# A change to a kernel

A Trainium2 kernel in Tile. Each change is traced through the code before it is run; then its result is given, and at the end why.

## The inputs

From the reference program:

~~~python
D_MODEL = 2048
BATCH = 1
SEQ = 256
DEPTH = 2
CHUNK = 64
Q_BLOCK = 128
HEAD_DIM = 128
EPS = 1e-6
A_HEADS = 6
A_DIM = A_HEADS * HEAD_DIM
B_HEADS = 6
B_Q_LORA = 512
B_KV_LORA = 256
B_NOPE = 128
B_ROPE = 64
B_V = 128
B_DIM = B_HEADS * B_V
ROPE_THETA = 10000.0
C_HEADS = 4
C_QK = 64
C_V = 2 * C_QK
C_DIM = C_HEADS * C_V
REL_BUCKETS = 32
REL_MAX_DIST = 128
D_MIX = A_DIM + B_DIM + C_DIM
IN_SIZES = (A_DIM, A_DIM, A_DIM, A_HEADS, A_DIM,
            B_Q_LORA, B_KV_LORA, B_ROPE, B_DIM,
            2 * C_HEADS * C_QK, 2 * C_HEADS * C_QK, C_DIM, C_DIM)
IN_OFFSETS = tuple(int(v) for v in np.cumsum(IN_SIZES)[:-1])
N_IN = int(sum(IN_SIZES))
kernel_name = "hybrid_fox_mla_diff_stream_encoder"
_drawn_inputs = setup_inputs
def setup_inputs(seed: int = 0) -> dict:
    key = jax.random.key(seed)
    ks = jax.random.split(key, 20)
    nrm = lambda k, shape, s: jax.random.normal(k, shape, jnp.float32) * s
    return {
        "x": nrm(ks[0], (BATCH, SEQ, D_MODEL), 1.0),
        "norm_g": 1.0 + nrm(ks[1], (DEPTH, D_MODEL), 0.02),
        "w_in": nrm(ks[2], (DEPTH, D_MODEL, N_IN), D_MODEL ** -0.5),
        "b_forget": jax.random.uniform(ks[3], (DEPTH, A_HEADS), jnp.float32, 1.0, 4.0),
        "mla_q_norm_g": 1.0 + nrm(ks[4], (DEPTH, B_Q_LORA), 0.02),
        "w_uq": nrm(ks[5], (DEPTH, B_Q_LORA, B_HEADS * (B_NOPE + B_ROPE)), B_Q_LORA ** -0.5),
        "mla_kv_norm_g": 1.0 + nrm(ks[6], (DEPTH, B_KV_LORA), 0.02),
        "w_ukv": nrm(ks[7], (DEPTH, B_KV_LORA, B_HEADS * (B_NOPE + B_V)), B_KV_LORA ** -0.5),
        "lambda_q1": nrm(ks[8], (DEPTH, C_QK), 0.1),
        "lambda_k1": nrm(ks[9], (DEPTH, C_QK), 0.1),
        "lambda_q2": nrm(ks[10], (DEPTH, C_QK), 0.1),
        "lambda_k2": nrm(ks[11], (DEPTH, C_QK), 0.1),
        "diff_subln_g": 1.0 + nrm(ks[12], (DEPTH, C_V), 0.02),
        "rel_bias": nrm(ks[13], (REL_BUCKETS, C_HEADS), 0.5),
        "w_out": nrm(ks[14], (DEPTH, D_MIX, D_MODEL), D_MIX ** -0.5),
        "final_norm_g": 1.0 + nrm(ks[15], (D_MODEL,), 0.02),
    }
def setup_inputs(seed=0):
    import zlib
    import numpy as np
    out = dict(_drawn_inputs(seed))
    spreads = {}
    factors = {'norm_g': 3.759,
     'mla_q_norm_g': 8.0,
     'mla_kv_norm_g': 8.0,
     'lambda_q1': 5.182,
     'lambda_k1': 2.682,
     'lambda_q2': 3.393,
     'lambda_k2': 4.754,
     'diff_subln_g': 8.0,
     'final_norm_g': 2.745}
    for name, (base, spread) in spreads.items():
        noise = np.random.default_rng([zlib.crc32(name.encode()), seed]).standard_normal(out[name].shape)
        drawn = base * np.exp(spread * noise) if base else spread * noise
        out[name] = __import__('jax').numpy.asarray(drawn.astype(out[name].dtype))
    for name, factor in factors.items():
        out[name] = (out[name] * factor).astype(out[name].dtype)
    return out
~~~

## The kernel

This version passes the check below.

~~~python
import math
from contextlib import ExitStack
import numpy as np
import concourse.bass as bass
import concourse.tile as tile
from concourse import mybir
from concourse._compat import with_exitstack
F32 = mybir.dt.float32
F32R = mybir.dt.float32r
I32 = mybir.dt.int32
AF = mybir.ActivationFunctionType
ALU = mybir.AluOpType
P = 128
D = 2048
S = 256
L = 2
KC = D // P
EPS = 1e-6
NA, NB, NC = 6, 6, 4
QL, KVL, ROPE = 512, 256, 64
SCALE_A = 1.0 / math.sqrt(128)
SCALE_B = 1.0 / math.sqrt(192)
SCALE_C = 1.0 / math.sqrt(64)
BIG = 1.0e30
FLT_BIG = 3.0e38
LAM_INIT = [0.8 - 0.6 * math.exp(-0.3 * l) for l in range(L)]
OFF = {}
_o = 0
for _n, _s in (("aq", 768), ("ak", 768), ("av", 768), ("af", 6), ("ag", 768), ("cq", QL), ("ckv", KVL),
               ("kr", ROPE), ("bg", 768), ("dq", 512), ("dk", 512), ("dv", 512), ("dg", 512)):
    OFF[_n] = _o
    _o += _s
NAT = {"n0": 384 + 6 + ROPE, "n1": 384, "n2": 512}
def layer_slots():
    t = ["n0"]
    t += [f"cq{i}" for i in range(4)] + [f"ckv{i}" for i in range(2)]
    for h in range(3):
        t += [f"aq{h}", f"ak{h}", f"ag{h}"]
    t += ["n1"]
    for h in range(3, 6):
        t += [f"aq{h}", f"ak{h}"] + ([f"ag{h}"] if h < 5 else ["n2", "ag5", "uqr"])
    for h in range(4):
        t += [f"dq{h}", f"dk{h}"] + ([f"dg{h}"] if h < 1 else [])
    for h in range(6):
        t += [f"uqk{h}"] + ([f"uv{h}"] if h % 2 == 0 else []) + [f"bg{h}"]
    t += ["dg1", "dg2", "dg3"]
    t += [f"wo{i}" for i in range(KC)]
    return t
def parts_of(name):
    if name in NAT:
        return [2 * NAT[name]] * 8
    if name == "uqr":
        return [2 * 384] * 2
    if name.startswith("uqk"):
        return [768]
    if name.startswith("uv"):
        return [512]
    return [1024] * 2
SLOTS = [(l, n) for l in range(L) for n in layer_slots()]
PARTS = []
_off = 0
for _l, _n in SLOTS:
    for _w in parts_of(_n):
        PARTS.append((_off, _w))
        _off += P * _w
WTOT = _off
MAXW = max(w for _, w in PARTS)
MIXED = [("a", h) for h in range(6)] + [("d", 0)] + [("b", h) for h in range(4)] + [
    ("d", 1), ("d", 2), ("b", 4), ("b", 5), ("d", 3)]
BLK = ((0, slice(0, 128)), (1, slice(128, 384)))
G0, GF, GQ, GKV, GS, NCOL = 0, 32, 48, 56, 60, 62
CMA, CMB, CID, CTR, CCO, CSI, NCST = 0, 128, 384, 512, 768, 896, 1024
@with_exitstack
def trunk(ctx: ExitStack, tc: tile.TileContext, xT, ws, cols, rows, relw, csts, oneh, out):
    nc = tc.nc
    PSUM = bass.MemoryType.PSUM
    const = ctx.enter_context(tc.tile_pool(name="const", bufs=1))
    wp = ctx.enter_context(tc.tile_pool(name="wp", bufs=1))
    ap_ = ctx.enter_context(tc.tile_pool(name="act", bufs=1))
    tp = ctx.enter_context(tc.tile_pool(name="tmp", bufs=2))
    dr = ctx.enter_context(tc.tile_pool(name="dr", bufs=1, space=bass.MemoryType.DRAM))
    pj = ctx.enter_context(tc.tile_pool(name="pj", bufs=3, space=PSUM))
    pss = ctx.enter_context(tc.tile_pool(name="pss", bufs=2, space=PSUM))
    pst = ctx.enter_context(tc.tile_pool(name="pst", bufs=1, space=PSUM))
    pso = ctx.enter_context(tc.tile_pool(name="pso", bufs=1, space=PSUM))
    psm = ctx.enter_context(tc.tile_pool(name="psm", bufs=1, space=PSUM))
    ctx.enter_context(tc.manual_schedule())
    V, A, G, T = nc.vector, nc.scalar, nc.gpsimd, nc.tensor
    RB, HB = 4, 5
    raw_t, half_t = {}, {}
    st = {"load": 0, "split": 0}
    def load_to(r):
        while st["load"] <= min(r, len(PARTS) - 1):
            i = st["load"]
            off, w = PARTS[i]
            t = wp.tile([P, MAXW], F32, tag="raw", name=f"raw{i}", bufs=RB)
            src = ws[off:off + P * w].rearrange("(p f) -> p f", p=P)
            n = 2 if i == 0 else 1
            for j in range(n):
                if i < 8:
                    load_start(i, j, n)
                c = slice(j * w // n, (j + 1) * w // n)
                nc.sync.dma_start(out=t[:, c], in_=src[:, c])
            raw_t[i] = t
            st["load"] += 1
    def split_to(j):
        while st["split"] <= min(j, len(PARTS) - 1):
            i = st["split"]
            w = PARTS[i][1]
            load_to(i)
            hi = wp.tile([P, MAXW], F32R, tag="whi", name=f"whi{i}", bufs=HB)
            lo = wp.tile([P, MAXW], F32R, tag="wlo", name=f"wlo{i}", bufs=HB)
            src = raw_t.pop(i)[:, :w]
            n = 2 if i == 0 else 1
            for j in range(n):
                if i < 8:
                    split_start(i, j, n)
                c = slice(j * w // n, (j + 1) * w // n)
                A.activation(hi[:, c], src[:, c], AF.Copy)
                V.tensor_tensor(out=lo[:, c], in0=src[:, c], in1=hi[:, c].bitcast(F32), op=ALU.subtract)
            half_t[i] = (hi, lo)
            load_to(i + RB)
            st["split"] += 1
    x0 = []
    def load_start(i, j, n):
        if i % 2 == 0 and j == 0:
            x0.append(ap_.tile([P, 4, S], F32, tag="v", name=f"x0_{i // 2}", bufs=3))
        c = slice(2 * (i % 2) + j, 2 * (i % 2) + j + 2 // n)
        nc.sync.dma_start(out=x0[-1][:, c, :], in_=xT[i // 2].rearrange("p (c t) -> p c t", c=4)[:, c, :])
    def split_start(i, j, n):
        for c in range(2 * i + j, 2 * i + j + 2 // n):
            xc = x0[i // 2][:, c % 4, :]
            X_now.chunk_hi(c, xc)
            X_now.chunk_lo(c, xc)
            X_now.square(c, xc, G, c % 2 == 1)
        if i == 3:
            G.dma_start(out=cst, in_=csts)
            G.dma_start(out=rowt, in_=rows[:, :2 * NA].to_broadcast([P, 2 * NA]))
        elif i == 7:
            G.dma_start(out=relt, in_=relw)
            G.dma_start(out=onet, in_=oneh)
    clock = [0]
    tasks = []
    def later(dt, fn):
        tasks.append((clock[0] + dt, fn))
    def tick(most=3):
        clock[0] += 1
        done = 0
        i = 0
        while i < len(tasks) and done < most:
            if tasks[i][0] <= clock[0]:
                fn = tasks.pop(i)[1]
                fn()
                done += 1
            else:
                i += 1
    nexth = [0]
    def take():
        j = nexth[0]
        nexth[0] += 1
        split_to(j)
        return half_t.pop(j)
    def after():
        split_to(nexth[0] - 1 + HB - 1)
        tick()
    colt = const.tile([P, NCOL], F32, name="colt")
    cst = const.tile([P, NCST], F32, name="cst")
    rowt = const.tile([P, 2 * NA], F32, name="rowt")
    relt = const.tile([32, NC], F32, name="relt")
    onet = ap_.tile([32, 512], F32, tag="rb", name="onet")
    lamc = const.tile([P, L], F32, name="lamc")
    A.dma_start(out=colt, in_=cols)
    epst = const.tile([P, 1], F32, name="epst")
    V.memset(epst, EPS)
    warm = tp.tile([P, 1], F32, tag="nm0", name="warm")
    V.memset(warm, 0.0)
    A.activation(warm, warm, AF.Exp)
    maskA, maskB = cst[:, CMA:CMA + 128], cst[:, CMB:CMB + 256]
    ident, tri = cst[:, CID:CID + P], cst[:, CTR:CTR + 256]
    ones = cst[:, CTR + 128:CTR + 256]
    one = cst[:, CTR + 128:CTR + 129]
    cosF = cst[:, CCO:CCO + 128].rearrange("p (q e) -> p q e", q=2)
    sinF = cst[:, CSI:CSI + 128].rearrange("p (q e) -> p q e", q=2)
    x1d = dr.tile([KC // 4, P, 1024], F32, name="x1d")
    cumd = dr.tile([NA, S], F32, name="cumd")
    reld = dr.tile([NC, P, 512], F32, name="reld")
    def load_x(l, g, eng):
        t = ap_.tile([P, 4, S], F32, tag="v", name=f"xg{l}_{g}", bufs=3)
        src = xT[g] if l == 0 else x1d[g]
        eng.dma_start(out=t, in_=src.rearrange("p (c t) -> p c t", c=4))
        return t
    def newton(y, u, v):
        V.scalar_tensor_tensor(out=u, in0=y, scalar=-0.5, in1=y, op0=ALU.mult, op1=ALU.mult)
        V.tensor_tensor(out=u, in0=u, in1=v, op=ALU.mult)
        V.scalar_tensor_tensor(out=y, in0=u, scalar=1.5, in1=y, op0=ALU.add, op1=ALU.mult)
    def rsqrt(v, n, name, eng=V):
        y = tp.tile([P, n], F32, tag="rsy", name=f"y_{name}")
        u = tp.tile([P, n], F32, tag="rsu", name=f"u_{name}")
        V.tensor_scalar(out=y.bitcast(I32), in0=v.bitcast(I32), scalar1=-0.5, scalar2=1597463007.0,
                        op0=ALU.mult, op1=ALU.add)
        for _ in range(3 if eng is V else 0):
            newton(y, u, v)
        for _ in range(0 if eng is V else 3):
            eng.tensor_tensor(out=u, in0=y, in1=y, op=ALU.mult)
            eng.tensor_tensor(out=u, in0=u, in1=v, op=ALU.mult)
            eng.tensor_scalar(out=u, in0=u, scalar1=-0.5, scalar2=1.5, op0=ALU.mult, op1=ALU.add)
            eng.tensor_tensor(out=y, in0=y, in1=u, op=ALU.mult)
        return y
    class X:
        def __init__(self, l):
            self.l = l
            self.h = ap_.tile([P, KC, 2, S], F32R, tag="h", name=f"h{l}")
            self.sq = ap_.tile([P, S], F32, tag="sqx", name=f"sqx{l}")
        def square(self, c, xc, eng, act=False):
            if c == 0:
                eng.tensor_tensor(out=self.sq, in0=xc, in1=xc, op=ALU.mult)
            else:
                t = tp.tile([P, S], F32, tag="sqt", name=f"sqt{self.l}_{c}")
                if act:
                    A.activation(t, xc, AF.Square)
                else:
                    eng.tensor_tensor(out=t, in0=xc, in1=xc, op=ALU.mult)
                eng.tensor_tensor(out=self.sq, in0=self.sq, in1=t, op=ALU.add)
        def chunk_hi(self, c, xc):
            A.activation(self.h[:, c, 0, :], xc, AF.Copy, scale=self.g(c))
        def chunk_lo(self, c, xc):
            V.scalar_tensor_tensor(out=self.h[:, c, 1, :], in0=xc, scalar=self.g(c),
                                   in1=self.h[:, c, 0, :].bitcast(F32), op0=ALU.mult, op1=ALU.subtract)
        def g(self, c):
            return colt[:, G0 + 16 * self.l + c:G0 + 16 * self.l + c + 1]
    def sums(dst, sq):
        for q in range(2):
            T.matmul(dst[:, q:q + 1], lhsT=sq[:, q * P:(q + 1) * P], rhs=one, start=True, stop=True)
    def spread(dst, col):
        n = col.shape[1]
        for q in range(n):
            T.matmul(dst[:, q * P:(q + 1) * P], lhsT=col[:, q:q + 1].to_broadcast([P, P]), rhs=ident,
                     start=True, stop=True)
    X_now = X(0)
    load_to(RB - 1)
    def rel_task():
        p = psm.tile([P, 512], F32, tag="psm", name="ps_rel")
        T.matmul(p[:NC, :], lhsT=relt, rhs=onet, start=True, stop=True)
        t = ap_.tile([NC, 512], F32, tag="v", name="relrow", bufs=3)
        A.activation(t, p[:NC, :], AF.Copy, scale=-1.0)
        G.dma_start(out=reld, in_=t.unsqueeze(1).to_broadcast([NC, P, 512]))
    def lam_task():
        lamt = ap_.tile([P, 2 * 4 * 64], F32, tag="v", name="lamt", bufs=3)
        G.dma_start(out=lamt, in_=rows[:, 2 * NA:].to_broadcast([P, 2 * 4 * 64]))
        later(4, lambda: lam_go(lamt))
    def lam_go(lamt):
        lv = lamt.rearrange("p (l k e) -> p l k e", l=L, k=4)
        for l in range(L):
            pr = tp.tile([P, 2, 64], F32, tag="junk", name=f"lampr{l}", bufs=1)
            V.tensor_tensor(out=pr[:, 0, :], in0=lv[:, l, 0, :], in1=lv[:, l, 1, :], op=ALU.mult)
            V.tensor_tensor(out=pr[:, 1, :], in0=lv[:, l, 2, :], in1=lv[:, l, 3, :], op=ALU.mult)
            sm = tp.tile([P, 2], F32, tag="lamsm", name=f"lamsm{l}", bufs=1)
            V.reduce_sum(out=sm, in_=pr, axis=mybir.AxisListType.X)
            A.activation(sm, sm, AF.Exp)
            V.tensor_tensor(out=lamc[:, l:l + 1], in0=sm[:, 0:1], in1=sm[:, 1:2], op=ALU.subtract)
            V.tensor_scalar(out=lamc[:, l:l + 1], in0=lamc[:, l:l + 1], scalar1=LAM_INIT[l], scalar2=None,
                            op0=ALU.add)
    class Layer:
        def __init__(self, l, x):
            self.l, self.x = l, x
            self.n = f"L{l}"
            self.m = ap_.tile([P, KC, 2, S], F32R, tag="m2", name=f"m{l}")
            self.mixed = set()
            self.v, self.qk, self.bias, self.sg, self.ct = {}, {}, {}, {}, {}
        def stat(self):
            p = psm.tile([P, 512], F32, tag="psm", name=f"ps_st{self.n}")
            sums(p, self.x.sq)
            v = tp.tile([P, 2], F32, tag="rsv", name=f"v_x{self.n}")
            V.tensor_scalar(out=v, in0=p[:, 0:2], scalar1=1.0 / D, scalar2=EPS, op0=ALU.mult, op1=ALU.add)
            y = rsqrt(v, 2, f"x{self.n}")
            self.rs = ap_.tile([P, 2], F32, tag="rs", name=f"rs{self.n}")
            V.tensor_copy(out=self.rs, in_=y)
            self.rsb = ap_.tile([P, S], F32, tag="rsb", name=f"rsb{self.n}")
            def go():
                p2 = psm.tile([P, 512], F32, tag="psm", name=f"ps_sp{self.n}")
                spread(p2, self.rs)
                V.tensor_copy(out=self.rsb, in_=p2[:, :S])
            return go
        def feat(self, ps, k0, n, hi, lo, wcol, src, wide=True):
            act, kc = src
            for i in range(n):
                k = k0 + i
                w = slice(wcol + i * P, wcol + (i + 1) * P)
                first, last = k == 0, k == kc - 1
                if wide:
                    T.matmul(ps, lhsT=hi[:, w], rhs=act[:, k, :, :].rearrange("p s t -> p (s t)"), start=first,
                             stop=False)
                    T.matmul(ps[:, S:], lhsT=lo[:, w], rhs=act[:, k, 0, :], start=False, stop=last)
                else:
                    T.matmul(ps, lhsT=hi[:, w], rhs=act[:, k, 0, :], start=first, stop=False)
                    T.matmul(ps, lhsT=hi[:, w], rhs=act[:, k, 1, :], start=False, stop=False)
                    T.matmul(ps, lhsT=lo[:, w], rhs=act[:, k, 0, :], start=False, stop=last)
        def natural(self, pq, k0, n, hi, lo, width, src):
            act, kc = src
            for i in range(n):
                k = k0 + i
                w = slice(i * width, (i + 1) * width)
                for q in pq:
                    t = slice(q * P, (q + 1) * P)
                    T.matmul(pq[q][:, :width], lhsT=act[:, k, 0, t], rhs=hi[:, w], start=(k == 0), stop=False)
                    T.matmul(pq[q][:, :width], lhsT=act[:, k, 0, t], rhs=lo[:, w], start=False, stop=False)
                    T.matmul(pq[q][:, :width], lhsT=act[:, k, 1, t], rhs=hi[:, w], start=False, stop=(k == kc - 1))
        def run(self, name):
            src = (self.x.h, KC)
            if name in NAT:
                w = NAT[name]
                pool, tag = (pss, "pss") if name == "n0" else (pj, "pj")
                pq = {q: pool.tile([P, 512], F32, tag=tag, name=f"pj{self.n}{name}_{q}") for q in range(2)}
                for j in range(8):
                    hi, lo = take()
                    self.natural(pq, 2 * j, 2, hi, lo, w, src)
                    after()
                if name == "n0":
                    later(4, lambda: self.post_n0(pq))
                else:
                    getattr(self, "post_" + name)(pq)
            elif name == "uqr":
                pq = {q: pj.tile([P, 512], F32, tag="pj", name=f"pj{self.n}{name}_{q}") for q in range(2)}
                for j in range(2):
                    hi, lo = take()
                    self.natural(pq, 2 * j, 2, hi, lo, 384, self.cqs)
                    after()
                self.post_uqr(pq)
            elif name.startswith("uqk"):
                h = int(name[3:])
                hi, lo = take()
                ps = pj.tile([P, 512], F32, tag="pj", name=f"pj{self.n}uq{h}")
                self.feat(ps[:, :S], 0, 4, hi, lo, 0, self.cqs, False)
                self.feat(ps[:, S:], 0, 2, hi, lo, 512, self.ckvs, False)
                after()
                self.qk["b", h] = qk = ap_.tile([P, 2 * S], F32, tag="qk", name=f"qk{self.n}b{h}", bufs=2)
                V.tensor_tensor(out=qk, in0=ps, in1=self.rb, op=ALU.mult)
                later(1, lambda: self.split("b", h, 2))
            elif name.startswith("uv"):
                h = int(name[2:])
                hi, lo = take()
                ps = pj.tile([P, 512], F32, tag="pj", name=f"pj{self.n}uv{h}")
                for q in range(2):
                    self.natural({q: ps[:, q * S:(q + 1) * S]}, 0, 2, hi, lo, 2 * P, self.ckvs)
                after()
                t = ap_.tile([P, 2, 2 * P], F32, tag="v", name=f"v{self.n}b{h}", bufs=3)
                for q in range(2):
                    A.activation(t[:, q, :], ps[:, q * S:(q + 1) * S], AF.Copy, scale=self.rkv[:, q:q + 1])
                self.v["b", h], self.v["b", h + 1] = (t, 0), (t, 1)
            else:
                ps = pj.tile([P, 512], F32, tag="pj", name=f"pj{self.n}{name}")
                wo = name.startswith("wo")
                if wo:
                    src = (self.m, KC)
                wide = (self.l, name) != (L - 1, f"wo{KC - 1}")
                for j in range(2):
                    while wo and not self.mixed.issuperset(range(8 * j + 8)):
                        tick(4)
                    hi, lo = take()
                    self.feat(ps if wide else ps[:, :S], 8 * j, 8, hi, lo, 0, src, wide)
                    after()
                kind = name.rstrip("0123456789")
                getattr(self, "post_" + kind)(int(name[len(kind):]), ps)
        def whole(self, ps):
            t = tp.tile([P, S], F32, tag="half", name=f"t{self.n}{ps.name}")
            A.activation(t, ps[:, S:], AF.Copy)
            V.tensor_tensor(out=t, in0=ps[:, :S], in1=t, op=ALU.add)
            return t
        def post_v(self, pq, grp, h0, n, rs):
            t = ap_.tile([P, 2, n * P], F32, tag="v", name=f"v{self.n}{grp}{h0}", bufs=3)
            for q in range(2):
                A.activation(t[:, q, :], pq[q][:, :n * P], AF.Copy, scale=rs[:, q:q + 1])
            for i in range(n):
                self.v[grp, h0 + i] = (t, i)
        def post_n0(self, pq):
            n, l = self.n, self.l
            z = tp.tile([P, 2, NA], F32, tag="fz", name=f"fz{n}", bufs=1)
            for q in range(2):
                V.scalar_tensor_tensor(out=z[:, q, :], in0=pq[q][:, 384:390], scalar=self.rs[:, q:q + 1],
                                       in1=rowt[:, NA * l:NA * (l + 1)], op0=ALU.mult, op1=ALU.add)
            kx = tp.tile([P, 2, ROPE], F32, tag="gt", name=f"kx{n}", bufs=1)
            self.post_v(pq, "a", 0, 3, self.rs)
            for q in range(2):
                A.activation(kx[:, q, :], pq[q][:, 390:454], AF.Copy, scale=self.rs[:, q:q + 1])
            e = tp.tile([P, 2, NA], F32, tag="fe", name=f"fe{n}", bufs=1)
            lf = tp.tile([P, 2, NA], F32, tag="lf", name=f"lf{n}", bufs=1)
            V.scalar_tensor_tensor(out=e, in0=z, scalar=-1.0, in1=z, op0=ALU.mult, op1=ALU.max)
            def logs():
                A.activation(e, e, AF.Exp, scale=-1.0)
                A.activation(e, e, AF.Ln, bias=1.0)
                later(1, lambda: V.scalar_tensor_tensor(out=lf, in0=z, scalar=0.0, in1=e, op0=ALU.min,
                                                        op1=ALU.subtract))
                later(3, cums)
            kp = tp.tile([P, 2, 192], F32, tag="qb", name=f"kp{n}", bufs=1)
            G.memset(kp, 0.0)
            b = tp.tile([P, 2, ROPE], F32, tag="junk", name=f"kb{n}", bufs=1)
            G.tensor_tensor(out=b[:, :, 0:32], in0=kx[:, :, 32:64], in1=sinF[:, :, 0:32], op=ALU.mult)
            G.tensor_tensor(out=b[:, :, 32:64], in0=kx[:, :, 0:32], in1=sinF[:, :, 32:64], op=ALU.mult)
            G.tensor_tensor(out=kx, in0=kx, in1=cosF, op=ALU.mult)
            G.tensor_tensor(out=kp[:, :, 64:128], in0=kx, in1=b, op=ALU.add)
            def cums():
                p = psm.tile([P, 512], F32, tag="psm", name=f"ps_cum{n}")
                T.matmul(p[:NA, 0:S], lhsT=lf[:, 0, :], rhs=tri, start=True, stop=False)
                T.matmul(p[:NA, P:S], lhsT=lf[:, 1, :], rhs=tri[:, 0:P], start=False, stop=True)
                c = tp.tile([NA, S], F32, tag="m", name=f"cumr{n}")
                V.tensor_copy(out=c, in_=p[:NA, 0:S])
                G.dma_start(out=cumd, in_=c)
                self.cum_rows(0)
                later(2, cumq)
            def cumq():
                p = psm.tile([P, 512], F32, tag="psm", name=f"ps_cuq{n}")
                T.matmul(p[:, 0:NA], lhsT=tri[:, 0:P], rhs=lf[:, 0, :], start=True, stop=True)
                T.matmul(p[:, NA:2 * NA], lhsT=ones, rhs=lf[:, 0, :], start=True, stop=False)
                T.matmul(p[:, NA:2 * NA], lhsT=tri[:, 0:P], rhs=lf[:, 1, :], start=False, stop=True)
                self.cumq = ap_.tile([P, 2, NA], F32, tag="cumq", name=f"cumq{n}")
                V.tensor_copy(out=self.cumq.rearrange("p q h -> p (q h)"), in_=p[:, 0:2 * NA])
            def keyT():
                p = psm.tile([P, 512], F32, tag="psm", name=f"ps_krT{n}")
                for q in range(2):
                    T.transpose(p[:, q * P:(q + 1) * P], kp[:, q, 64:192], ident)
                    T.transpose(p[:, S + q * P:S + (q + 1) * P], kp[:, q, 0:128], ident)
                p = p.rearrange("p (a t) -> p a t", a=2)
                self.krT = ap_.tile([P, 2, P], F32, tag="krT", name=f"krT{n}")
                self.krh = ap_.tile([P, 2, S], F32R, tag="krh", name=f"krh{n}")
                self.krl = ap_.tile([P, 2, S], F32R, tag="krl", name=f"krl{n}")
                A.activation(self.krT, p[:, :, 0:P], AF.Copy)
                A.activation(self.krh, p, AF.Copy)
                V.tensor_tensor(out=self.krl, in0=p, in1=self.krh.bitcast(F32), op=ALU.subtract)
            later(2, logs)
            later(6, keyT)
        def cum_rows(self, h):
            self.cumb = ap_.tile([P, 3, S], F32, tag="big", name=f"cumb{self.n}{h}")
            G.dma_start(out=self.cumb, in_=cumd[h:h + 3].unsqueeze(0).to_broadcast([P, 3, S]))
        def post_n1(self, pq):
            self.post_v(pq, "a", 3, 3, self.rs)
        def post_n2(self, pq):
            self.post_v(pq, "d", 0, 4, self.rs)
        def post_q(self, grp, h, ps, scale):
            self.qk[grp, h] = qk = ap_.tile([P, 2 * S], F32, tag="qk", name=f"qk{self.n}{grp}{h}", bufs=2)
            V.scalar_tensor_tensor(out=qk[:, :S], in0=self.whole(ps), scalar=-scale, in1=self.rsb,
                                   op0=ALU.mult, op1=ALU.mult)
        def post_k(self, grp, h, ps):
            V.tensor_tensor(out=self.qk[grp, h][:, S:], in0=self.whole(ps), in1=self.rsb, op=ALU.mult)
            later(1, lambda: self.split(grp, h, 1))
        def split(self, grp, h, dt):
            qk = self.qk.pop((grp, h))
            hi = ap_.tile([P, 384], F32R, tag="qkhi", name=f"qkhi{self.n}{grp}{h}", bufs=2)
            lo = ap_.tile([P, 384], F32R, tag="qklo", name=f"qklo{self.n}{grp}{h}", bufs=2)
            A.activation(hi, qk[:, P:], AF.Copy)
            V.tensor_tensor(out=lo, in0=qk[:, P:], in1=hi.bitcast(F32), op=ALU.subtract)
            later(dt, lambda: self.scores(grp, h, qk, hi, lo))
        def post_aq(self, h, ps):
            later(1, lambda: self.decay(h))
            self.post_q("a", h, ps, SCALE_A)
        def post_ak(self, h, ps):
            self.post_k("a", h, ps)
        def relative(self, h):
            self.bias["d", h] = b = tp.tile([P, 384], F32, tag="dec", name=f"rel{self.n}{h}")
            base = reld[:]
            for c0, n, first in ((0, 128, 255), (128, 256, 127)):
                G.dma_start(out=b[:, c0:c0 + n],
                            in_=bass.AP(base.tensor, base.offset + h * P * 512 + first, [[511, P], [1, n]]))
            G.memset(b[0:64, 64:128], BIG)
            G.memset(b[0:64, 320:384], BIG)
        def post_dq(self, h, ps):
            self.relative(h)
            self.post_q("d", h, ps, SCALE_C)
        def post_dk(self, h, ps):
            self.post_k("d", h, ps)
        def gate(self, grp, h, ps):
            g = tp.tile([P, S], F32, tag="g", name=f"g{self.n}{grp}{h}")
            V.tensor_tensor(out=g, in0=self.whole(ps), in1=self.rsb, op=ALU.mult)
            def curve():
                t = tp.tile([P, S], F32, tag="gt", name=f"gt{self.n}{grp}{h}", bufs=1)
                A.activation(t, g, AF.Tanh, scale=0.5)
                later(1, lambda: go(t))
            def go(t):
                s = ap_.tile([P, S], F32, tag="sg", name=f"sg{self.n}{grp}{h}", bufs=3)
                V.scalar_tensor_tensor(out=s, in0=t, scalar=1.0, in1=g, op0=ALU.add, op1=ALU.mult)
                self.sg[grp, h] = s
                if grp == "d":
                    self.join(h)
            later(1, curve)
        def post_ag(self, h, ps):
            self.gate("a", h, ps)
        def post_bg(self, h, ps):
            self.gate("b", h, ps)
        def post_dg(self, h, ps):
            self.gate("d", h, ps)
        def join(self, h):
            if h in self.ct and ("d", h) in self.sg:
                self.mix(MIXED.index(("d", h)), self.ct.pop(h), 0.5 * (1.0 - LAM_INIT[self.l]), self.sg.pop(("d", h)))
        def mix(self, c, o, scale, s):
            m = tp.tile([P, S], F32, tag="m", name=f"m{self.n}{c}")
            V.scalar_tensor_tensor(out=m, in0=o, scalar=scale, in1=s, op0=ALU.mult, op1=ALU.mult)
            def split():
                A.activation(self.m[:, c, 0, :], m, AF.Copy)
                G.tensor_tensor(out=self.m[:, c, 1, :], in0=m, in1=self.m[:, c, 0, :].bitcast(F32),
                                op=ALU.subtract)
                self.mixed.add(c)
            later(1, split)
        def latent(self, i, ps, first, last, name, gcol):
            if i == 0:
                h = ap_.tile([P, 4 if name == "cq" else 2, 2, S], F32R, tag=name, name=f"{name}{self.n}")
                sq = ap_.tile([P, S], F32, tag="sqx" if name == "cq" else "ckvsq", name=f"{name}sq{self.n}")
                self.lat = getattr(self, "lat", {})
                self.lat[name] = (h, sq)
            h, sq = self.lat[name]
            t = tp.tile([P, S], F32, tag="g", name=f"lt{self.n}{name}{i}")
            V.tensor_tensor(out=t, in0=self.whole(ps), in1=self.rsb, op=ALU.mult)
            g = colt[:, gcol + i:gcol + i + 1]
            later(1, lambda: A.activation(h[:, i, 0, :], t, AF.Copy, scale=g))
            later(2, lambda: V.scalar_tensor_tensor(out=h[:, i, 1, :], in0=t, scalar=g,
                                                    in1=h[:, i, 0, :].bitcast(F32), op0=ALU.mult, op1=ALU.subtract))
            if i == 0:
                G.tensor_tensor(out=sq, in0=t, in1=t, op=ALU.mult)
            else:
                u = tp.tile([P, S], F32, tag="sqt", name=f"ls{self.n}{name}{i}")
                G.tensor_tensor(out=u, in0=t, in1=t, op=ALU.mult)
                G.tensor_tensor(out=sq, in0=sq, in1=u, op=ALU.add)
        def post_cq(self, i, ps):
            self.latent(i, ps, i == 0, i == 3, "cq", GQ + 4 * self.l)
        def post_ckv(self, i, ps):
            self.latent(i, ps, i == 0, i == 1, "ckv", GKV + 2 * self.l)
            if i == 1:
                self.cqs, self.ckvs = (self.lat["cq"][0], 4), (self.lat["ckv"][0], 2)
                later(6, self.latstat)
        def latstat(self):
            n = self.n
            p = psm.tile([P, 512], F32, tag="psm", name=f"ps_ls{n}")
            sums(p[:, 0:2], self.lat["cq"][1])
            sums(p[:, 2:4], self.lat["ckv"][1])
            v = tp.tile([P, 4], F32, tag="rsv4", name=f"v_l{n}", bufs=1)
            V.tensor_scalar(out=v[:, 0:2], in0=p[:, 0:2], scalar1=1.0 / QL, scalar2=EPS, op0=ALU.mult, op1=ALU.add)
            V.tensor_scalar(out=v[:, 2:4], in0=p[:, 2:4], scalar1=1.0 / KVL, scalar2=EPS, op0=ALU.mult, op1=ALU.add)
            y = rsqrt(v, 4, f"l{n}")
            self.rl = ap_.tile([P, 4], F32, tag="rl", name=f"rl{n}")
            V.tensor_scalar(out=self.rl[:, 0:2], in0=y[:, 0:2], scalar1=-SCALE_B, scalar2=None, op0=ALU.mult)
            V.tensor_copy(out=self.rl[:, 2:4], in_=y[:, 2:4])
            self.rqs, self.rkv = self.rl[:, 0:2], self.rl[:, 2:4]
            def go():
                p2 = psm.tile([P, 512], F32, tag="psm", name=f"ps_lb{n}")
                spread(p2, self.rl)
                self.rb = ap_.tile([P, 2 * S], F32, tag="rb", name=f"rb{n}")
                A.activation(self.rb, p2, AF.Copy)
            later(2, go)
        def post_uqr(self, pq):
            n = self.n
            self.qrT = ap_.tile([P, 3, P], F32, tag="big", name=f"qrT{n}")
            self.qrh = ap_.tile([P, 3, P], F32R, tag="qrh", name=f"qrh{n}")
            self.qrl = ap_.tile([P, 3, P], F32R, tag="qrl", name=f"qrl{n}")
            for q in range(2):
                qx = tp.tile([P, NB, ROPE], F32, tag="s1", name=f"qx{n}{q}")
                A.activation(qx.rearrange("p h e -> p (h e)"), pq[q][:, :384], AF.Copy, scale=self.rqs[:, q:q + 1])
                b = tp.tile([P, NB, ROPE], F32, tag="qb", name=f"qb{n}{q}", bufs=1)
                G.tensor_tensor(out=b[:, :, 0:32], in0=qx[:, :, 32:64],
                                in1=sinF[:, q, 0:32].unsqueeze(1).to_broadcast([P, NB, 32]), op=ALU.mult)
                G.tensor_tensor(out=b[:, :, 32:64], in0=qx[:, :, 0:32],
                                in1=sinF[:, q, 32:64].unsqueeze(1).to_broadcast([P, NB, 32]), op=ALU.mult)
                G.tensor_tensor(out=qx, in0=qx, in1=cosF[:, q, :].unsqueeze(1).to_broadcast([P, NB, ROPE]),
                                op=ALU.mult)
                G.tensor_tensor(out=qx, in0=qx, in1=b, op=ALU.add)
                def go(q=q, qx=qx):
                    p = psm.tile([P, 512], F32, tag="psm", name=f"ps_qr{n}{q}")
                    for i in range(3):
                        T.transpose(p[:, i * P:(i + 1) * P], qx[:, 2 * i:2 * i + 2, :].rearrange("p h e -> p (h e)"),
                                    ident)
                    p = p[:, :384].rearrange("p (i t) -> p i t", i=3)
                    A.activation(self.qrh if q else self.qrT, p, AF.Copy)
                    if q:
                        V.tensor_tensor(out=self.qrl, in0=p, in1=self.qrh.bitcast(F32), op=ALU.subtract)
                later(4 + q, go)
        def decay(self, h):
            self.bias["a", h] = b = tp.tile([P, 384], F32, tag="dec", name=f"dec{self.n}{h}")
            cq = [self.cumq[:, t, h:h + 1] for t in range(2)]
            rows = self.cumb[:, h % 3, :]
            for o, t, k in ((0, 0, 0), (256, 1, 128)):
                V.scalar_tensor_tensor(out=b[:, o:o + P], in0=rows[:, k:k + P], scalar=cq[t], in1=maskA,
                                       op0=ALU.subtract, op1=ALU.add)
            V.tensor_scalar(out=b[:, P:2 * P], in0=rows[:, 0:P], scalar1=cq[1], scalar2=None, op0=ALU.subtract)
            if h == 2:
                self.cum_rows(3)
        def scores(self, grp, h, qk, hi, lo):
            n = f"{self.n}{grp}{h}"
            rows = [slice(0, 64), slice(64, 128)] if grp == "d" else [slice(0, P)]
            if grp == "b":
                bias = (maskB[:, P:], maskB)
            else:
                b = self.bias.pop((grp, h))
                bias = [b[:, c] for _, c in BLK]
            ss, ms = [], []
            for i, r in enumerate(rows):
                ps = pss.tile([P, 512], F32, tag="pss", name=f"pss{n}_{i}")
                prods = [(0, qk[r, 0:P], qk[r, S:S + P])]
                for a, b in ((hi, hi), (hi, lo), (lo, hi)):
                    prods.append((1, a[r, 0:P], b[r, P:384]))
                if grp == "b":
                    prods.insert(1, (0, self.qrT[:, h // 2, :], self.krT[:, h % 2, :]))
                    for a, b in ((self.qrh, self.krh), (self.qrh, self.krl), (self.qrl, self.krh)):
                        prods.append((1, a[:, h // 2, :], b[:, h % 2, :]))
                for j, (t, a, b) in enumerate(prods):
                    T.matmul(ps[:, BLK[t][1]], lhsT=a, rhs=b, start=(j == 0 or prods[j - 1][0] != t),
                             stop=(j + 1 == len(prods) or prods[j + 1][0] != t))
                s = tp.tile([P, 384], F32, tag=f"s{i}", name=f"s{n}_{i}")
                m = tp.tile([P, 2], F32, tag=f"nm{i}", name=f"nm{n}_{i}")
                for t, c in BLK:
                    V.tensor_tensor_reduce(out=s[:, c], in0=ps[:, c], in1=bias[t], scale=1.0, scalar=FLT_BIG,
                                           op0=ALU.add, op1=ALU.min, accum_out=m[:, t:t + 1])
                ss.append(s)
                ms.append(m)
            later(1, lambda: self.exps(grp, h, ss, ms))
        def exps(self, grp, h, ss, ms):
            e = tp.tile([P, 4], F32, tag="es", name=f"es{self.n}{grp}{h}")
            for i, (s, m) in enumerate(zip(ss, ms)):
                for t, c in BLK:
                    A.activation(s[:, c], s[:, c], AF.Exp, bias=m[:, t:t + 1], scale=-1.0,
                                 accum_out=e[:, 2 * i + t:2 * i + t + 1])
            later(1, lambda: self.norms(grp, h, ss, e))
        def norms(self, grp, h, ss, e):
            n = 2 * len(ss)
            r = tp.tile([P, 4], F32, tag="r", name=f"r{self.n}{grp}{h}")
            V.reciprocal(out=r[:, :n], in_=e[:, :n])
            s = ss[0]
            if grp == "d":
                s2 = ss[1]
                V.tensor_scalar(out=r[:, 2:4], in0=r[:, 2:4], scalar1=lamc[:, self.l:self.l + 1], scalar2=None,
                                op0=ALU.mult)
                for t, c in BLK:
                    V.tensor_scalar(out=s2[:, c], in0=s2[:, c], scalar1=r[:, 2 + t:3 + t], scalar2=None, op0=ALU.mult)
            for t, c in BLK:
                if grp == "d":
                    V.scalar_tensor_tensor(out=s[:, c], in0=s[:, c], scalar=r[:, t:t + 1], in1=s2[:, c],
                                           op0=ALU.mult, op1=ALU.subtract)
                else:
                    V.tensor_scalar(out=s[:, c], in0=s[:, c], scalar1=r[:, t:t + 1], scalar2=None, op0=ALU.mult)
            later(2, lambda: self.turn(grp, h, s))
        def turn(self, grp, h, s):
            n = f"{self.n}{grp}{h}"
            p = pst.tile([P, 512], F32, tag="pst", name=f"pst{n}")
            for i in range(3):
                T.transpose(p[:, i * P:(i + 1) * P], s[:, i * P:(i + 1) * P], ident)
            w = tp.tile([P, 384], F32, tag="w", name=f"w{n}")
            A.activation(w, p[:, :384], AF.Copy)
            later(2, lambda: self.values(grp, h, w))
        def values(self, grp, h, w):
            n = f"{self.n}{grp}{h}"
            if grp != "d" and (grp, h) not in self.sg:
                return later(1, lambda: self.values(grp, h, w))
            vt, i = self.v.pop((grp, h))
            v0, v1 = vt[:, 0, i * P:(i + 1) * P], vt[:, 1, i * P:(i + 1) * P]
            o = pso.tile([P, 512], F32, tag="pso", name=f"pso{n}")
            if grp != "d":
                T.matmul(o[:, 0:S], lhsT=v0, rhs=w[:, 0:S], start=True, stop=False)
                T.matmul(o[:, P:S], lhsT=v1, rhs=w[:, S:384], start=False, stop=True)
                self.mix(MIXED.index((grp, h)), o[:, 0:S], 0.5, self.sg.pop((grp, h)))
                return
            T.matmul(o[:, 0:P], lhsT=w[:, 0:P], rhs=v0, start=True, stop=True)
            T.matmul(o[:, P:S], lhsT=w[:, P:S], rhs=v0, start=True, stop=False)
            T.matmul(o[:, P:S], lhsT=w[:, S:384], rhs=v1, start=False, stop=True)
            if h == 0:
                self.ssd = ap_.tile([P, NC, 2], F32, tag="ssd", name=f"ssd{self.n}")
            c = ap_.tile([P, S], F32, tag="cn", name=f"cn{n}", bufs=2)
            A.activation(c, o[:, 0:S], AF.Copy)
            for t in range(2):
                j = tp.tile([P, P], F32, tag="junk", name=f"junk{n}{t}", bufs=1)
                A.activation(j, o[:, t * P:(t + 1) * P], AF.Square, accum_out=self.ssd[:, h, t:t + 1])
            def inverse():
                v = tp.tile([P, 2], F32, tag="rsv", name=f"v_d{n}")
                V.tensor_scalar(out=v, in0=self.ssd[:, h, :], scalar1=1.0 / 128, scalar2=EPS,
                                op0=ALU.mult, op1=ALU.add)
                y = rsqrt(v, 2, f"d{n}", G)
                later(2, lambda: scale(y))
            def scale(y):
                for t in range(2):
                    V.tensor_scalar(out=c[:, t * P:(t + 1) * P], in0=c[:, t * P:(t + 1) * P], scalar1=y[:, t:t + 1],
                                    scalar2=None, op0=ALU.mult)
                later(1, go)
            def go():
                p = psm.tile([P, 512], F32, tag="psm", name=f"psc{n}")
                for t in range(2):
                    T.transpose(p[:, t * P:(t + 1) * P], c[:, t * P:(t + 1) * P], ident)
                ct = ap_.tile([P, S], F32, tag="ct", name=f"ct{n}", bufs=4)
                A.activation(ct, p[:, 0:S], AF.Copy, scale=colt[:, GS + self.l:GS + self.l + 1])
                self.ct[h] = ct
                self.join(h)
            later(1, inverse)
        def begin_out(self):
            self.xg = {}
            if self.l + 1 < L:
                self.xn = X(self.l + 1)
            else:
                self.fin = ap_.tile([P, KC, S], F32, tag="h", name="fin")
                self.xn = None
                self.fsq = ap_.tile([P, S], F32, tag="sqx", name="fsq")
            for g in range(2):
                self.xg[g] = load_x(self.l, g, G)
        def post_wo(self, c, ps):
            g, i = divmod(c, 4)
            if i == 0 and g + 2 < 4:
                self.xg[g + 2] = load_x(self.l, g + 2, G)
            xc = self.xg[g][:, i, :]
            if self.xn is not None or c < KC - 1:
                V.tensor_tensor(out=xc, in0=self.whole(ps), in1=xc, op=ALU.add)
            else:
                V.tensor_tensor(out=xc, in0=ps[:, :S], in1=xc, op=ALU.add)
            if self.xn is not None:
                self.xn.square(c, xc, G)
                later(1, lambda: self.xn.chunk_hi(c, xc))
                later(2, lambda: self.xn.chunk_lo(c, xc))
                if i == 3:
                    G.dma_start(out=x1d[g].rearrange("p (c t) -> p c t", c=4), in_=self.xg[g])
            else:
                if c == 1:
                    t = tp.tile([P, 1], F32, tag="nm0", name="early")
                    A.activation(t, epst, AF.Sqrt)
                A.activation(self.fin[:, c, :], xc, AF.Copy, scale=colt[:, GF + c:GF + c + 1])
                if c == 0:
                    G.tensor_tensor(out=self.fsq, in0=xc, in1=xc, op=ALU.mult)
                    return
                t = tp.tile([P, S], F32, tag="sqt", name=f"fsq{c}")
                if c < KC - 1:
                    G.tensor_tensor(out=t, in0=xc, in1=xc, op=ALU.mult)
                    G.tensor_tensor(out=self.fsq, in0=self.fsq, in1=t, op=ALU.add)
                else:
                    V.tensor_tensor(out=t, in0=xc, in1=xc, op=ALU.mult)
                    self.fsq = (self.fsq, t)
        def finish(self):
            ps = [psm.tile([P, 512], F32, tag="psm", name="ps_fin0"), pso.tile([P, 512], F32, tag="pso", name="ps_fin1")]
            a, b = self.fsq
            for last, sq in ((False, a), (True, b)):
                for q in range(2):
                    T.matmul(ps[q][:, 0:1], lhsT=sq[:, q * P:(q + 1) * P], rhs=one, start=not last, stop=last)
            v = tp.tile([P, 2], F32, tag="rsv", name="v_fin")
            y = tp.tile([P, 2], F32, tag="rsy", name="y_fin")
            u = tp.tile([P, 2], F32, tag="rsu", name="u_fin")
            for q in range(2):
                A.activation(y[:, q:q + 1], ps[q][:, 0:1], AF.Sqrt, scale=1.0 / D, bias=epst)
                V.tensor_scalar(out=v[:, q:q + 1], in0=ps[q][:, 0:1], scalar1=1.0 / D, scalar2=EPS,
                                op0=ALU.mult, op1=ALU.add)
            V.reciprocal(out=y, in_=y)
            newton(y, u, v)
            rb = psm.tile([P, 512], F32, tag="psm", name="ps_finb")
            spread(rb, y)
            c = 0
            for g, n in enumerate((1, 2, 2, 2, 2, 2, 2, 3)):
                f = self.fin[:, c:c + n, :]
                V.tensor_tensor(out=f, in0=f, in1=rb[:, :S].unsqueeze(1).to_broadcast([P, n, S]), op=ALU.mult)
                (A if g % 2 else nc.sync).dma_start(out=out[c:c + n].rearrange("c p t -> p c t"), in_=f)
                c += n
    for l in range(L):
        lay = Layer(l, X_now)
        go = []
        later(9, lambda: go.append(lay.stat()))
        later(10, lambda: go.pop()())
        if l == 0:
            later(15, lam_task)
            later(21, rel_task)
        for name in layer_slots():
            if name == "wo0":
                lay.begin_out()
            lay.run(name)
        X_now = lay.xn
    lay.finish()
def _t5_buckets(rel):
    starts = np.array([8, 12, 16, 23, 32, 46, 64, 91])
    n = np.abs(rel)
    large = 7 + np.searchsorted(starts, n, side="right")
    return (rel > 0) * 16 + np.where(n < 8, n, large)
def _constants():
    f = np.float32
    c = np.zeros((P, NCST), f)
    p = np.arange(P)
    k1 = np.arange(128)
    k2 = np.arange(256)
    c[:, CMA:CMA + 128] = np.where(k1[None] > p[:, None], f(BIG), f(0))
    c[:, CMB + 128:CMB + 256] = np.where(k1[None] // 64 > p[:, None] // 64, f(BIG), f(0))
    c[:, CID:CID + 128] = np.eye(P, dtype=f)
    c[:, CTR:CTR + 256] = (k2[None] >= p[:, None])
    inv = (f(10000.0) ** (-np.arange(32, dtype=f) / f(32))).astype(f)
    for q in range(2):
        ang = (p + 128 * q).astype(f)[:, None] * inv[None]
        co, si = np.cos(ang).astype(f), np.sin(ang).astype(f)
        c[:, CCO + 64 * q:CCO + 64 * (q + 1)] = np.concatenate([co, co], 1)
        c[:, CSI + 64 * q:CSI + 64 * (q + 1)] = np.concatenate([-si, si], 1)
    one = np.zeros((32, 512), f)
    b = _t5_buckets(np.arange(511) - 255)
    one[b, np.arange(511)] = 1
    return c, one
def _pack(w_in, w_uq, w_ukv, w_out):
    def blocks(w, c0, n):
        return w[:, c0:c0 + n].reshape(-1, P, n).transpose(1, 0, 2)
    parts = []
    for l, name in SLOTS:
        wi, uq, ukv = w_in[l], w_uq[l], w_ukv[l]
        wo = w_out[l].reshape(KC, P, D)[[{"a": 0, "b": 6, "d": 12}[g] + h for g, h in MIXED]].reshape(D, D)
        if name == "n0":
            w = np.concatenate([blocks(wi, OFF["av"], 384), blocks(wi, OFF["af"], 6), blocks(wi, OFF["kr"], 64)], 2)
        elif name == "n1":
            w = blocks(wi, OFF["av"] + 384, 384)
        elif name == "n2":
            w = blocks(wi, OFF["dv"], 512)
        elif name == "uqr":
            w = uq.reshape(QL, NB, 192)[:, :, 128:].reshape(4, P, 384).transpose(1, 0, 2)
        elif name.startswith("uqk"):
            h = int(name[3:])
            w = np.concatenate([blocks(uq, 192 * h, 128).reshape(P, 512), blocks(ukv, 256 * h, 128).reshape(P, 256)], 1)
        elif name.startswith("uv"):
            h = int(name[2:])
            w = np.concatenate([blocks(ukv, 256 * i + 128, 128) for i in (h, h + 1)], 2)
        else:
            kind = name.rstrip("0123456789")
            i = int(name[len(kind):])
            w = blocks(wo, P * i, P) if kind == "wo" else blocks(wi, OFF[kind] + P * i, P)
        w = w.reshape(P, -1)
        at = 0
        for tot in parts_of(name):
            parts.append(w[:, at:at + tot].reshape(-1))
            at += tot
    return np.concatenate(parts)
def kernel(**inputs):
    import concourse.bacc as _bacc
    from concourse.bass_utils import run_bass_kernel_spmd as _run
    i = {k: np.asarray(v) for k, v in inputs.items()}
    def col(a, n):
        return a.reshape(-1, n, P).transpose(2, 0, 1).reshape(P, -1)
    cst, one = _constants()
    arrays = {
        "xT": np.ascontiguousarray(i["x"][0].T.reshape(4, 4, P, S).transpose(0, 2, 1, 3).reshape(4, P, 4 * S)),
        "ws": _pack(i["w_in"], i["w_uq"], i["w_ukv"], i["w_out"]),
        "cols": np.ascontiguousarray(np.concatenate([
            col(i["norm_g"], 16), col(i["final_norm_g"], 16), col(i["mla_q_norm_g"], 4), col(i["mla_kv_norm_g"], 2),
            col(i["diff_subln_g"], 1)], 1)),
        "rows": np.ascontiguousarray(np.concatenate([
            i["b_forget"].reshape(-1),
            np.stack([i["lambda_q1"], i["lambda_k1"], i["lambda_q2"], i["lambda_k2"]], 1).reshape(-1)])[None]),
        "relw": np.ascontiguousarray(i["rel_bias"]),
        "csts": cst,
        "oneh": one,
    }
    nc = _bacc.Bacc("TRN2", target_bir_lowering=False, num_devices=1)
    args = {n: nc.dram_tensor(f"in_{n}", a.shape, mybir.dt.from_np(a.dtype), kind="ExternalInput").ap()
            for n, a in arrays.items()}
    out = nc.dram_tensor("out_x", (KC, P, S), F32, kind="ExternalOutput").ap()
    with tile.TileContext(nc) as tc:
        trunk(tc, out=out, **args)
    r = _run(nc, [{f"in_{n}": a for n, a in arrays.items()}], core_ids=[0])
    y = r.results[0]["out_x"]
    return np.ascontiguousarray(y.reshape(D, S).T)[None]
~~~

## The check

Each version is built for the chip and then run in the instruction-level simulator with its race detector on. The run must end, and the outputs must be finite and agree with the reference within bounds. A version can fail by a data race, a semaphore race, a deadlock, NaN or inf, wrong values, a read of memory that it has not written, or a refusal by the build. The simulator fills memory that was never written with NaN and refuses most reads of bytes that still belong to an earlier tile. Tile gives a tile its slot at its first write; tiles of one tag take their slots in the order in which the code first writes them, while other ready work may be reordered; a deadlock over slots is found when the kernel is built.

## Change 1, to the kernel above

~~~diff
--- before.py
+++ after.py
@@ -118,21 +118,32 @@
                 c = slice(j * w // n, (j + 1) * w // n)
                 A.activation(hi[:, c], src[:, c], AF.Copy)
                 V.tensor_tensor(out=lo[:, c], in0=src[:, c], in1=hi[:, c].bitcast(F32), op=ALU.subtract)
+            if 5 <= i < 10:
+                square_start(i - 5)
             half_t[i] = (hi, lo)
             load_to(i + RB)
             st["split"] += 1
-    x0 = []
+    x0 = ap_.tile([P, KC, S], F32, tag="m2", name="x0")
     def load_start(i, j, n):
-        if i % 2 == 0 and j == 0:
-            x0.append(ap_.tile([P, 4, S], F32, tag="v", name=f"x0_{i // 2}", bufs=3))
         c = slice(2 * (i % 2) + j, 2 * (i % 2) + j + 2 // n)
-        nc.sync.dma_start(out=x0[-1][:, c, :], in_=xT[i // 2].rearrange("p (c t) -> p c t", c=4)[:, c, :])
+        nc.sync.dma_start(out=x0[:, 4 * (i // 2):4 * (i // 2) + 4, :][:, c, :],
+                          in_=xT[i // 2].rearrange("p (c t) -> p c t", c=4)[:, c, :])
+    def square_start(i):
+        q = [x0[:, 4 * j:4 * j + 4, :] for j in range(4)]
+        if i < 4:
+            A.activation(q[i], q[i], AF.Square)
+            if i % 2:
+                V.tensor_tensor(out=q[i - 1], in0=q[i - 1], in1=q[i], op=ALU.add)
+        else:
+            V.tensor_tensor(out=q[0], in0=q[0], in1=q[2], op=ALU.add)
+            V.tensor_tensor(out=x0[:, 0:2, :], in0=x0[:, 0:2, :], in1=x0[:, 2:4, :], op=ALU.add)
+            V.tensor_tensor(out=x0[:, 0, :], in0=x0[:, 0, :], in1=x0[:, 1, :], op=ALU.add)
+            X_now.sq = x0[:, 0, :]
     def split_start(i, j, n):
         for c in range(2 * i + j, 2 * i + j + 2 // n):
-            xc = x0[i // 2][:, c % 4, :]
+            xc = x0[:, c, :]
             X_now.chunk_hi(c, xc)
             X_now.chunk_lo(c, xc)
-            X_now.square(c, xc, G, c % 2 == 1)
         if i == 3:
             G.dma_start(out=cst, in_=csts)
             G.dma_start(out=rowt, in_=rows[:, :2 * NA].to_broadcast([P, 2 * NA]))
@@ -170,6 +181,11 @@
     onet = ap_.tile([32, 512], F32, tag="rb", name="onet")
     lamc = const.tile([P, L], F32, name="lamc")
     A.dma_start(out=colt, in_=cols)
+    idle = tp.tile([P, 384], F32R, tag="qb", name="idle", bufs=1)
+    V.memset(idle.bitcast(F32), 0.0)
+    ps_idle = psm.tile([P, 512], F32, tag="psm", name="ps_idle")
+    for i in range(9):
+        T.matmul(ps_idle[:, :384], lhsT=idle[:, :P], rhs=idle, start=True, stop=True)
     epst = const.tile([P, 1], F32, name="epst")
     V.memset(epst, EPS)
     warm = tp.tile([P, 1], F32, tag="nm0", name="warm")
@@ -210,16 +226,13 @@
         def __init__(self, l):
             self.l = l
             self.h = ap_.tile([P, KC, 2, S], F32R, tag="h", name=f"h{l}")
-            self.sq = ap_.tile([P, S], F32, tag="sqx", name=f"sqx{l}")
-        def square(self, c, xc, eng, act=False):
+            self.sq = ap_.tile([P, S], F32, tag="sqx", name=f"sqx{l}") if l else None
+        def square(self, c, xc, eng):
             if c == 0:
                 eng.tensor_tensor(out=self.sq, in0=xc, in1=xc, op=ALU.mult)
             else:
                 t = tp.tile([P, S], F32, tag="sqt", name=f"sqt{self.l}_{c}")
-                if act:
-                    A.activation(t, xc, AF.Square)
-                else:
-                    eng.tensor_tensor(out=t, in0=xc, in1=xc, op=ALU.mult)
+                eng.tensor_tensor(out=t, in0=xc, in1=xc, op=ALU.mult)
                 eng.tensor_tensor(out=self.sq, in0=self.sq, in1=t, op=ALU.add)
         def chunk_hi(self, c, xc):
             A.activation(self.h[:, c, 0, :], xc, AF.Copy, scale=self.g(c))
@@ -264,7 +277,7 @@
         def __init__(self, l, x):
             self.l, self.x = l, x
             self.n = f"L{l}"
-            self.m = ap_.tile([P, KC, 2, S], F32R, tag="m2", name=f"m{l}")
+            self.m = None
             self.mixed = set()
             self.v, self.qk, self.bias, self.sg, self.ct = {}, {}, {}, {}, {}
         def stat(self):
@@ -491,6 +504,8 @@
             if h in self.ct and ("d", h) in self.sg:
                 self.mix(MIXED.index(("d", h)), self.ct.pop(h), 0.5 * (1.0 - LAM_INIT[self.l]), self.sg.pop(("d", h)))
         def mix(self, c, o, scale, s):
+            if self.m is None:
+                self.m = ap_.tile([P, KC, 2, S], F32R, tag="m2", name=f"m{self.l}")
             m = tp.tile([P, S], F32, tag="m", name=f"m{self.n}{c}")
             V.scalar_tensor_tensor(out=m, in0=o, scalar=scale, in1=s, op0=ALU.mult, op1=ALU.mult)
             def split():
~~~

### Trace

**Step 1. Hunks in order.**
- `split_to`: calls `square_start(i - 5)` for parts 5 to 9.
- `x0`: from a list of `[P, 4, S]` tiles (tag "v", three slots) to one `[P, KC, S]` F32 tile, tag "m2", one slot. `load_start` indexes it by group.
- `square_start`: new; squares and sums in place in `x0` on A and V, then rebinds `X_now.sq`.
- `split_start`: reads `x0[:, c, :]` and no longer squares.
- Start-up: `idle` (tag "qb", F32R), a memset through a bitcast, nine matmuls into `ps_idle` (tag "psm").
- `X`: `sq` is None for layer 0; `square` loses `act`.
- `Layer.m`: None, allocated in `mix`, tag "m2".

**Step 2. When do the squares run, relative to the reads of x?**
In `split_to`, the inner `for j in range(n)` overwrites the parameter `j`, so the loop must be run by hand.
- `take()` number 1 calls `split_to(0)`. Part 0 has n = 2 and leaves j = 1. Then 1 <= 1 holds, so part 1 is split and leaves j = 0. Then 2 <= 0 is false, and `st["split"]` is 2.
- `after()` number 1 calls `split_to(4)`. Part 2 is split, j becomes 0, and the loop stops.
- `after()` number k splits part k + 1. Number 4 reaches part 5 and number 8 reaches part 9.

Parts go strictly in sequence either way. Part p converts chunks 2p and 2p+1.
- At part 5, `square_start(0)` overwrites chunks 0..3, which parts 0 and 1 consumed.
- At part 6, q[1] is chunks 4..7, consumed by parts 2 and 3.
- At part 7, q[2] is chunks 8..11, from parts 4 and 5.
- At part 8, q[3] is chunks 12..15, from parts 6 and 7.

Every `chunk_hi` on A and `chunk_lo` on V is therefore traced before its square. The cross-engine write-after-read (A overwriting what V reads) is on one tile, and Tile tracks that and emits the semaphore.

**Step 3. Is the sum right?**
Square 0 leaves q0². Square 1 leaves q1², then q0 += q1. Square 2 leaves q2². Square 3 leaves q3², then q2 += q3. Trip 4 does q0 += q2, so chunks 0..3 hold four partial sums over all 16. Then chunks 0:2 += 2:4, and chunk 0 += chunk 1. All 16 chunks are counted once. Output and first input coincide exactly, and the other operand is disjoint, so no shifted overlap arises. Both SBUF inputs start at partition 0, so the quadrant hang that the Trainium skill describes for VectorE inputs in different quadrants does not apply. The fp32 summation order changes.

**Step 4. Is `sq` set before `stat` reads it?**
`later(9, ...)` is queued at clock 0, so `stat` runs in the ninth tick. Part 9 is split in `after()` number 8, before that call's tick 8. `X_now` is still layer 0's object then, and the same object is `lay.x`. The margin is one tick, but `X_now.sq = x0[:, 0, :]` comes first. `sums` slices `sq[:, q * P:(q + 1) * P]` from a `[P, 256]` view, which is legal as the fp32 `lhsT`. Had the rebinding come late, `sq` would be None and tracing would fail; the count excludes that.

**Step 5. Loading x.**
For i = 0, n = 2: j = 0 gives c = slice(0, 1), and j = 1 gives slice(1, 2). For i = 1: slice(2, 4). For i = 7: base 12, slice(2, 4), so chunks 14 and 15. Source `xT[i // 2]` uses the same `c`. All 16 chunks are written before `split_start(i, ...)` because `load_to(i)` precedes the split. The loads no longer wait for a "v" slot.

**Step 6. Can x0 and m collide over the single "m2" slot?**
`x0` is written first. Its last access is layer 0's `sums` at clock 9. The first `mix` needs `values` of head a0, which needs `aq0`, `ak0` and `ag0`. Those follow n0 (8 takes) and the six latent slots (12 takes), beyond clock 20. So m0's first write comes after all accesses to `x0` in code order, and its wait points only backwards. No cycle forms. The slot is sized to the largest tile of the tag: m is 16·2·256·4 = 32 KiB, as before, and `x0` is 16 KiB.

**Step 7. Could `self.m` be None where used?**
In `run`, `src = (self.m, KC)` for a "wo" slot is evaluated before the wait on `mixed`. By wo0 of either layer the "a" heads have long been mixed: they start in the first third of the slot list, and every later slot ticks. So `self.m` is already a tile. `mix` sets it before queuing its inner `split`. Layer 1's m is first written after layer 0's last `feat`, since `run("wo15")` ends before Layer 1 begins. That closes too.

**Step 8. "sqx" and "v" after the change.**
"sqx" now begins with the cq `sq`, then layer 1's `X.sq`, which `X(1)` creates because l is 1. The only remaining `square` call is `self.xn.square(c, xc, G)`, with no `act`. "v" loses four early tiles that were freed early, so its later order (v a0, lamt, relrow) only waits less.

**Step 9. The idle matmuls.**
`idle` is 384·4 = 1536 bytes, equal to `kp` (2·192·4), so "qb" does not grow. `V.memset(idle.bitcast(F32), 0.0)` writes all 384 columns before both operands read them; writing through a bitcast is a tracked access, as a bitcast shares the tile's bytes. Output is 384 fp32 columns, 1536 bytes, inside one 2 KiB bank. Each matmul has `start=True`, so the bits of that bank are cleared and overwritten each time; the PSUM page of the Trainium skill gives that rule for `first_mm`. The result is zero and never read. The next "psm" tile, `ps_stL0`, waits for these matmuls, which depend on one memset only. "qb" passes next to `kp`, long after.

Could the build object to an F32R operand whose producer wrote as F32? Every other F32R operand in the kernel is written through an F32R view, so this is the one new form. The Trainium skill states no rule that producers must round, and zero is exact in any rounding. The question stays open as a builder risk.

**Step 10. Other details.**
The module-level loop variable `i` in `trunk` is not read by nested functions, which bind their own. `AF.Square` was already used on A, so no unknown function enters. A squares 1024 fp32 elements in SBUF, within the size limit.

**Step 11. Weighing.**
No ordering, slot or value fault was found. The riskiest new access is `stat` reading `x0[:, 0, :]` in a slot that m later takes; `after()` number 8 preceding tick 9, and `mix` allocating m only at the first head, close it. The residual doubt is the F32-written zero tile feeding F32R matmuls, which could draw a refusal. The forecast is a pass.

Verdict before the run: it passes the check (chance of passing: 72 in 100).

### Result

The version passed the check. It also gave the right result on a Trainium2 chip.

## Why change 1 passed

A near version deadlocked:

~~~text
DeadlockException: Deadlock detected!
Tile raw17_460 (needed by I-461, InstDMACopy from kernel.py::103) is waiting for a slot of tag 'raw' of pool 'wp' (bufs=4); all of that tag's slots are held by raw13_331, raw14_355, raw15_399, raw16_437.
Tile sqx0_115 (needed by I-436, InstTensorTensor from kernel.py::140) is waiting for a slot of tag 'sqx' of pool 'act' (bufs=1); all of that tag's slots are held by cqsqL0_406.
If the tiles on a line above must be live at the same time, raise bufs= for their tag or give some of them another tag.
  line 858, in kernel: with tile.TileContext(nc) as tc:
~~~

From that version to this one:

~~~diff
--- before.py
+++ after.py
@@ -119,6 +119,6 @@
                 A.activation(hi[:, c], src[:, c], AF.Copy)
                 V.tensor_tensor(out=lo[:, c], in0=src[:, c], in1=hi[:, c].bitcast(F32), op=ALU.subtract)
-            if 8 <= i < 13:
-                square_start(i - 8)
+            if 5 <= i < 10:
+                square_start(i - 5)
             half_t[i] = (hi, lo)
             load_to(i + RB)
@@ -138,5 +138,6 @@
             V.tensor_tensor(out=q[0], in0=q[0], in1=q[2], op=ALU.add)
             V.tensor_tensor(out=x0[:, 0:2, :], in0=x0[:, 0:2, :], in1=x0[:, 2:4, :], op=ALU.add)
-            V.tensor_tensor(out=X_now.sq, in0=x0[:, 0, :], in1=x0[:, 1, :], op=ALU.add)
+            V.tensor_tensor(out=x0[:, 0, :], in0=x0[:, 0, :], in1=x0[:, 1, :], op=ALU.add)
+            X_now.sq = x0[:, 0, :]
     def split_start(i, j, n):
         for c in range(2 * i + j, 2 * i + j + 2 // n):
@@ -226,5 +227,5 @@
             self.l = l
             self.h = ap_.tile([P, KC, 2, S], F32R, tag="h", name=f"h{l}")
-            self.sq = ap_.tile([P, S], F32, tag="sqx", name=f"sqx{l}")
+            self.sq = ap_.tile([P, S], F32, tag="sqx", name=f"sqx{l}") if l else None
         def square(self, c, xc, eng):
             if c == 0:
~~~

The tightest place is the tick at which layer 0's sum of squares is read. The task queued by `later(9, lambda: go.append(lay.stat()))` runs in the ninth `after()`. Because the inner `j` shadows the parameter, call k splits part k + 1, so the eighth splits part 9. There `square_start(4)` finishes and `X_now.sq = x0[:, 0, :]` rebinds the name, one tick early. That sum lives in x0's own "m2" slot, and `mix` takes the slot for m only at the first head, well after clock 9.

The near version wrote `out=X_now.sq`, a tile of tag 'sqx', at part 12, in the eleventh `after()`. By then `stat` had already been traced, and `post_cq(0)`, after the tenth, had first written `cqsqL0`. Under the check's stated rule, a slot goes at the first write and in code order, so cqsq took the only slot. The message says exactly this: `sqx0_115`, needed by I-436, waits while `cqsqL0_406` holds it. The holder is released only by later work, likely the sums in `latstat`. The 'raw' line is likely a consequence: part 13's split on V stands behind I-436, so `raw13_331` is not released. With `if l else None`, layer 0's `X` has no 'sqx' tile, and that layer's only tile of the tag is `cqsqL0`.

The trace in hindsight. The forecast was right, and for the right cause. Step 4 decided it: part 9 in the eighth `after()`, `stat` in the ninth tick. Step 6 closed the "m2" slot and step 8 the 'sqx' order, although step 8 did not ask what a late layer-0 'sqx' write would do; the near run shows that. Recounted: call k gives part k + 1, 8 + 12 takes before the heads, 16 KiB against 32 KiB, 1536 bytes for `idle`. Step 10 is false in "module-level loop variable": that `i` is local to `trunk`; the conclusion stands, since the nested functions bind their own. The pass settles step 9's open doubt: the build accepts the zero tile written through `idle.bitcast(F32)`. No step rested on left-out lines.

To carry over. When a one-slot tile's first write is moved to a later part of a software-scheduled loop, recount at which tick its reader runs and whether another tile of the same tag is first written before it.
